# A change to a kernel

A Trainium2 kernel in Tile. Each change is traced through the code before it is run; then its result is given, and at the end why.

## The inputs

From the reference program:

~~~python
D_MODEL = 2048
BATCH = 1
SEQ = 256
DEPTH = 1
GRID_W = 64
CTX_LEN = 256
HEAD_DIM = 128
N_HEADS = D_MODEL // HEAD_DIM
N_KV_HEADS = N_HEADS // 4
WINDOW = 128
BLOCK = 128
C_CONV = D_MODEL
CONV_K = 31
FFN_HIDDEN = -(-8 * D_MODEL // (3 * 256)) * 256
ROPE_BASE = 10000.0
ALPHA = (2.0 * DEPTH) ** 0.25
BETA = (8.0 * DEPTH) ** -0.25
EPS = 1e-6
NEG_INF = -1e30
Q_COLS = N_HEADS * HEAD_DIM
KV_COLS = N_KV_HEADS * HEAD_DIM
OFF_K = Q_COLS
OFF_V = OFF_K + KV_COLS
OFF_GLU = OFF_V + KV_COLS
OFF_GATE = OFF_GLU + 2 * C_CONV
IN_COLS = OFF_GATE + 2 * D_MODEL
kernel_name = 'hybrid_gqa_conformer_dit_layer'
_first_inputs = setup_inputs
_narrow_inputs = setup_inputs
~~~

The reference program's inputs, by name, type and shape:

~~~text
x: float32 [1, 256, 2048]
c: float32 [1, 2048]
ctx: float32 [1, 256, 2048]
c_ctx: float32 [2048]
w_mod: float32 [1, 2048, 12288]
b_mod: float32 [1, 12288]
w_in: float32 [1, 2048, 11264]
attn_sink: float32 [1, 16]
conv_w: float32 [1, 31, 2048]
conv_b: float32 [1, 2048]
conv_norm_g: float32 [1, 2048]
conv_norm_b: float32 [1, 2048]
w_attn_proj: float32 [1, 2048, 2048]
w_conv_proj: float32 [1, 2048, 2048]
w_out: float32 [1, 2048, 2048]
ln1_g: float32 [1, 2048]
ln1_b: float32 [1, 2048]
w_ffn_in: float32 [1, 2048, 11264]
w_ffn_out: float32 [1, 5632, 2048]
ln2_g: float32 [1, 2048]
ln2_b: float32 [1, 2048]
~~~

## The kernel

This version passes the check below. Parts that the changes do not touch are left out, as marked.

~~~python
from contextlib import ExitStack
import numpy as np
import concourse.bass as bass
import concourse.tile as tile
from concourse import mybir
from concourse._compat import with_exitstack
F32 = mybir.dt.float32
F32R = mybir.dt.float32r
AF = mybir.ActivationFunctionType
OP = mybir.AluOpType
AX = mybir.AxisListType
ET = mybir.EngineType
PSUM = bass.MemoryType.PSUM
P = 128
SEQ = 256
D = 2048
KT = D // P
H = 16
HKV = 4
G = H // HKV
DH = 128
NK = 512
FF = 5632
NF = FF // P
TAPS = 31
PAD = TAPS // 2
GRID_W = 64
ALPHA = 2.0 ** 0.25
EPS = 1e-6
NEG = -1e30
SCALE = DH ** -0.5
OFF_K = H * DH
OFF_V = OFF_K + HKV * DH
OFF_A = OFF_V + HKV * DH
OFF_GT = OFF_A + D
OFF_GA = OFF_GT + D
OFF_GC = OFF_GA + D
LOADS = 4
HEAD_LOADS = 5
PIECES = (2, 2, 1, 1, 1)
RAWS = 3
TCKW = {}
SPLITS = 2
URGENT = 2000
BUDGET = (3.1, 2.9, 3.1, 3.1)
ROWS = (60, 35, 0, 45, 50, 70, 60, 25)
LN1_DVE = ((0, 2), ())
LN1_FROM = -1
LN1_TO = 1
LN1_MANUAL = {ET.PE, ET.SP, ET.DVE}
MANUAL = {ET.PE, ET.SP, ET.DVE}
MEMSET = 1
START_GAP = 1
ACT_TAPS = ()
Z_GAP = 4
LAST = 0
ROW_HALF = 1
EXTRA = 0.9
LATE = 5
FO_MAN = -1
LAST_COLS = ((0, 512), (512, 256), (768, 256))
OUT_COLS = (((0, 1024), (1024, 1024)), ((0, 512), (512, 512), (1024, 512), (1536, 256), (1792, 256)))
PE_ROWS = {"g1": 8}
ROW_GAP = 2
# ... lines 65 to 88 left out
def layer(ctx, tc, x, c, cx, c_ctx, w_mod, b_mod, w_in, attn_sink, conv_w, conv_b, conv_norm_g, conv_norm_b,
          w_attn_proj, w_conv_proj, w_out, ln1_g, ln1_b, w_ffn_in, w_ffn_out, ln2_g, ln2_b, consts, out):
    nc = tc.nc
    pe, act, dve, sp = nc.tensor, nc.scalar, nc.vector, nc.sync
    cp = ctx.enter_context(tc.tile_pool(name="cp", bufs=1))
    sb = ctx.enter_context(tc.tile_pool(name="sb", bufs=1))
    pp = ctx.enter_context(tc.tile_pool(name="pp", bufs=1, space=PSUM))
    ctx.enter_context(tc.manual_schedule(engines={ET.PE, ET.SP}))
    def t16(shape, name, dt=F32):
        return sb.tile(shape, dt, name=name, tag="t16", bufs=7)
    def t8(shape, name, dt=F32):
        return sb.tile(shape, dt, name=name, tag="t8", bufs=2)
    def sg(name, shape=(P, 512), dt=F32):
        return sb.tile(list(shape), dt, name=name, tag="sg", bufs=6)
    def small(n, name):
        return sb.tile([P, n], F32, name=name, tag="small" + name, bufs=2)
    def mm(name):
        return pp.tile([P, 512], F32, name=name, tag="mm", bufs=4)
    def aux(name):
        return pp.tile([P, 512], F32, name=name, tag="aux", bufs=2)
    def big(name):
        return pp.tile([P, 2, 512], F32, name=name, tag="big", bufs=1)
    flip = [0, True]
    def copy(o, i):
        flip[0] ^= 1
        if flip[0] or not flip[1]:
            act.activation(o, i, AF.Copy)
        else:
            dve.tensor_copy(o, i)
    def hi_lo(hi, lo, src):
        act.activation(hi, src, AF.Copy)
        dve.tensor_sub(lo, src, hi.bitcast(F32))
    cst = cp.tile([P, 1028], F32, name="cst")
    ident = cst[:, 0:128]
    ones = cst[:, 896:1024]
    sel = cst[:, 1024:1026]
    eps = cst[:, 1026:1027]
    rope_c = cst[:, 128:384].rearrange("p (t d) -> p t d", t=2)
    rope_s = cst[:, 384:640].rearrange("p (t d) -> p t d", t=2)
    masks = cst[:, 640:896].rearrange("p (t d) -> p t d", t=2)
    v1 = cp.tile([P, P], F32, name="v1")
    rows = lambda a: a.rearrange("o (k f) -> (o k) f", f=P)
    cc = cp.tile([32, P], F32, name="cc")
    sp.dma_start(cc[0:16], rows(c))
    sp.dma_start(cc[16:32], rows(c_ctx))
    sp.dma_start(cst[:, 0:128], consts[:, 0:128])
    act.dma_start(cst[:, 128:1028], consts[:, 128:1028])
    v2 = sb.tile([P, 4, P], F32, name="v2", tag="sg", bufs=6)
    cw_rows = conv_w.rearrange("t (k f) -> (t k) f", f=P)
    act.dma_start(v1[0:32], rows(b_mod[:, 0:2 * D]))
    act.dma_start(v2[:, 0:3, :], cw_rows[0:384].rearrange("(i p) f -> p i f", p=P))
    act.dma_start(v2[0:112, 3, :], cw_rows[384:496])
    for i, a in enumerate((conv_b, conv_norm_g, conv_norm_b, ln1_g, ln1_b)):
        act.dma_start(v1[32 + 16 * i:48 + 16 * i], rows(a))
    nsink = cp.tile([P, H], F32, name="nsink")
    sink = cp.tile([P, H], F32, name="sink")
    act.dma_start(sink, bass.AP(tensor=attn_sink.tensor, offset=attn_sink.offset, ap=[[0, P], [1, H]]))
    vT = cp.tile([P, 112], F32, name="vT")
    cwT = cp.tile([P, 496], F32, name="cwT")
    csil = cp.tile([P, KT, 32], F32, name="csil")
    ones_d = cp.tile([P, P], F32, name="ones_d")
    shv = cp.tile([P, KT, 2], F32, name="shv")
    scv = cp.tile([P, KT, 2], F32, name="scv")
    mvx = cp.tile([P, 2, 2], F32, name="mvx")
    rsx = cp.tile([P, 2], F32, name="rsx")
    mvc = cp.tile([P, 2, 2], F32, name="mvc")
    rsc = cp.tile([P, 2], F32, name="rsc")
    mod2 = cp.tile([P, 2, KT], F32, name="mod2")
    AB = cp.tile([P, 2, KT], F32, name="AB")
    conv_bT, cn_gT, cn_bT, ln1_gT, ln1_bT = (vT[:, 32 + 16 * i:48 + 16 * i] for i in range(5))
    def rstd(r, var, tmp):
        dve.tensor_scalar(tmp[0], var, EPS, None, op0=OP.add)
        act.activation(tmp[1], tmp[0], AF.Sqrt)
        dve.reciprocal(r, tmp[1])
        dve.tensor_tensor(tmp[1], r, r, OP.mult)
        dve.scalar_tensor_tensor(tmp[1], tmp[0], -0.5, tmp[1], OP.mult, OP.mult)
        dve.scalar_tensor_tensor(r, tmp[1], 1.5, r, OP.add, OP.mult)
    def row_stats(xt, mv, r, name):
        st = sb.tile([P, 2, 4, 6], F32, name="st" + name, tag="st", bufs=2)
        for t in range(2):
            for q in range(4):
                dve.bn_stats(st[:, t, q, :], xt[:, t, 512 * q:512 * (q + 1)])
            dve.bn_aggr(mv[:, t, :], st[:, t])
        tm = small(4, "rs")
        rstd(r, mv[:, :, 1], (tm[:, 0:2], tm[:, 2:4]))
    units = []
    now = [0, False]
    later = {}
    def defer(f, cost, half=0, d=1):
        if now[1]:
            later.setdefault((now[0] + d, half), []).append((f, cost))
        else:
            f()
    def run_later(half):
        t = 0
        for f, cost in later.pop((now[0], half), ()):
            f()
            t += cost
        return t
    class Unit:
        pass
    def unit(kind, src, work, post=None, shape=(P, 4, 512)):
        u = Unit()
        u.kind, u.src, u.work, u.post, u.shape = kind, src, work, post, list(shape)
        u.after, u.fill, u.extra, u.keep = [], None, 0.0, False
        units.append(u)
        return u
    def wsrc(w, k0, c0, nk=4, ncol=512):
        return w[k0 * P:(k0 + nk) * P, c0:c0 + ncol].rearrange("(k p) n -> p k n", p=P)
    def emit_load(u, i):
        if u.kind in ("call", "f"):
            u.src()
            return
        h = u.shape[1] // 2
        u.raw = []
        for n in range(2):
            raw = sb.tile([P, h, u.shape[2]], F32, name=f"raw{i}{n}", tag="raw", bufs=2 * RAWS)
            sp.dma_start(raw, u.src[:, h * n:h * n + h])
            u.raw.append(raw)
    def emit_split(u, i, half, later=False):
        nk, nc_ = u.shape[1:]
        h = max(1, nk // 2)
        a = h * half
        if half == 0:
            u.hi, u.lo = [], []
            if u.keep:
                u.both = t16([P, 2, nk, nc_], f"hl{i}", F32R)
        if u.keep:
            hi, lo = u.both[:, 0, a:a + h], u.both[:, 1, a:a + h]
        else:
            hi = sb.tile([P, h, nc_], F32R, name=f"hi{i}_{a}", tag="whi", bufs=2 * SPLITS)
            lo = sb.tile([P, h, nc_], F32R, name=f"lo{i}_{a}", tag="wlo", bufs=2 * SPLITS)
        u.hi += [hi[:, k] for k in range(h)]
        u.lo += [lo[:, k] for k in range(h)]
        src = u.raw[half]
        with tc.high_priority(offset=URGENT):
            act.activation(hi, src, AF.Copy)
            if later:
                return lambda: dve.tensor_sub(lo, src, hi.bitcast(F32))
            dve.tensor_sub(lo, src, hi.bitcast(F32))
    def mm_as(ps, xh, xl, k0, u, first, last, toks=(0, 1), nk=4, cols=None):
        for ki in range(nk):
            for i, t in enumerate(toks):
                ts = slice(P * t, P * t + P)
                a, b = xh[:, k0 + ki, ts], xl[:, k0 + ki, ts]
                f, l = first and ki == 0, last and ki == nk - 1
                outs = [(ps[i], slice(0, 512))] if cols is None else \
                    [(ps[i][n], slice(512 * j, 512 * j + 512)) for n, j in enumerate(cols)]
                for o, js in outs:
                    pe.matmul(o, a, u.hi[ki][:, js], start=f, stop=False, skip_group_check=True)
                    pe.matmul(o, a, u.lo[ki][:, js], start=False, stop=False, skip_group_check=True)
                for o, js in outs:
                    pe.matmul(o, b, u.hi[ki][:, js], start=False, stop=l, skip_group_check=True)
    def mm_ws(ps, xh, xl, k0, u, first, last):
        for ct, ki in [(ct, ki) for a in (0, 2) for ct in range(4) for ki in (a, a + 1)]:
            cs = slice(P * ct, P * ct + P)
            o = ps[ct // 2][:, 256 * (ct % 2):256 * (ct % 2) + 256]
            if True:
                k = k0 + ki
                l = last and ki == 3
                pe.matmul(o, u.hi[ki][:, cs], xh[:, k, :], start=first and ki == 0 and ct % 2 == 0, stop=False,
                          skip_group_check=True)
                pe.matmul(o, u.hi[ki][:, cs], xl[:, k, :], start=False, stop=False, skip_group_check=True)
                pe.matmul(o, u.lo[ki][:, cs], xh[:, k, :], start=False, stop=l, skip_group_check=True)
    def chunk(lst, mul, w, c0, x2, post, name, rate=0, late=False):
        st = {}
        held = []
        for q in range(4):
            def work(u, q=q):
                if q == 0:
                    st["ps"] = [mm(f"{name}{i}") for i in range(2)]
                if not late:
                    mul(st["ps"], x2[0], x2[1], 4 * q, u, q == 0, q == 3)
                    return
                held.append(u)
                mul([st["ps"][0]], x2[0], x2[1], 4 * q, u, q == 0, q == 3, (0,))
                if q == 3:
                    post(st["ps"], 0)
                    for n, i in enumerate((2, 3, 0, 1)):
                        mul([st["ps"][1]], x2[0], x2[1], 4 * i, held[i], n == 0, n == 3, (1,))
                        if n == 1:
                            env["low"] = split_next()
                            ln1_rest(0, range(4))
                            env["low"] += split_next()
                    post(st["ps"], 1)
            u = unit("w", wsrc(w, 4 * q, c0), work, (lambda: post(st["ps"])) if q == 3 and not late else None)
            u.keep = late and q < 2
            lst.append(u)
            add_rows(rate)
    class Lazy:
        def __init__(self):
            self.v = [None, None]
        def __getitem__(self, i):
            return self.v[i]
    hT, hcT, aT, yT, mT, h2T = (Lazy() for _ in range(6))
    env = {}
    def load_x(src, name):
        xt = t16([P, 2, D], name)
        for t in range(2):
            sp.dma_start(xt[:, t, :], src[P * t:P * t + P, :])
        env[name] = xt
    def norm_x(name, mv, r):
        xt = env[name]
        row_stats(xt, mv, r, name)
        for t in range(2):
            dve.tensor_scalar(xt[:, t, :], xt[:, t, :], mv[:, t, 0:1], r[:, t:t + 1], op0=OP.subtract, op1=OP.mult)
        xT = t16([P, KT, SEQ], name + "T")
        for k2 in range(KT // 2):
            ps = mm(f"{name}t{k2}").rearrange("p (k s) -> p k s", k=2)
            for i in range(2):
                for t in range(2):
                    k = 2 * k2 + i
                    pe.transpose(ps[:, i, P * t:P * t + P], xt[:, t, P * k:P * k + P], ident)
            act.activation(xT[:, 2 * k2:2 * k2 + 2, :], ps, AF.Copy)
        env[name + "T"] = xT
    def vectors():
        ps = aux("cps")
        pe.transpose(ps[:, 0:32], cc, ident[0:32, 0:32])
        dve.memset(csil, 0.0)
        act.activation(csil[:, :, 0:2], ps[:, 0:32].rearrange("p (s k) -> p k s", s=2), AF.Silu)
    def vectors2():
        ps = mm("vps")
        pe.transpose(ps[:, 0:112], v1[0:112], ident[0:112, 0:112])
        dve.tensor_copy(vT, ps[:, 0:112])
        ps = mm("vps2")
        for i in range(4):
            n = 128 if i < 3 else 112
            pe.transpose(ps[:, P * i:P * i + n], v2[0:n, i, :], ident[0:n, 0:n])
        dve.tensor_copy(cwT, ps[:, 0:496])
        dve.tensor_scalar(nsink, sink, -1.0, None, op0=OP.mult)
        dve.tensor_scalar(ones_d, ones, 1.0 / D, None, op0=OP.mult)
    def mod_head(k0, kind):
        st = {}
        c0 = (0, D)[kind] + P * k0
        def load(q):
            if f"wm{kind}" not in env:
                env[f"wm{kind}"] = t16([P, KT, 2 * P], f"wm{kind}")
            st["w"] = env[f"wm{kind}"]
            sp.dma_start(st["w"][:, 8 * q:8 * q + 8, :], wsrc(w_mod, 8 * q, c0, 8, 2 * P))
        def evac():
            st["a"] = sg(f"moda{k0}{kind}", (P, 2 * P))
            act.activation(st["a"], st["ps"][:, 0:2 * P], AF.Copy)
        def reduce():
            ps = aux(f"modr{k0}{kind}")
            for i in range(2):
                pe.matmul(ps[:, 2 * i:2 * i + 2], st["a"][:, P * i:P * i + P], sel, start=i == 0, stop=i == 1,
                          skip_group_check=True)
            ks = slice(k0, k0 + 2)
            bm = vT[:, 16 * kind + k0:16 * kind + k0 + 2].unsqueeze(2).to_broadcast([P, 2, 2])
            r = ps[:, 0:4].rearrange("p (k s) -> p k s", s=2)
            if kind == 0:
                dve.tensor_tensor(shv[:, ks, :], r, bm, OP.add)
            else:
                dve.scalar_tensor_tensor(scv[:, ks, :], r, 1.0, bm, OP.add, OP.add)
        us = []
        for q in range(2):
            def work(u, q=q):
                if q == 0:
                    st["ps"] = aux(f"mod{k0}{kind}")
                for i in range(8):
                    j = i % 4
                    pe.matmul(st["ps"][32 * j:32 * j + 32, 0:2 * P], csil[:, 8 * q + i, :], st["w"][:, 8 * q + i, :],
                              start=q == 0 and i < 4, stop=q == 1 and i >= 4, skip_group_check=True,
                              tile_position=(0, 32 * j))
            us.append(unit("f", lambda q=q: load(q), work, evac if q == 1 else None))
        return us, reduce
    def modulate(k0):
        if k0 == 0:
            hT.v = [t16([P, KT, SEQ], f"hhi", F32R), t16([P, KT, SEQ], f"hlo", F32R)]
        ks = slice(k0, k0 + 2)
        for s, src in ((1, "ctx"), (0, "x")):
            if s == 0:
                hi, lo = hT[0][:, ks, :], hT[1][:, ks, :]
            else:
                if k0 == 0:
                    env["hc"] = t8([P, 2, 2, 2, SEQ], "hc", F32R)
                hi, lo = (env["hc"][:, k0 // 2 % 2, i] for i in range(2))
            xT = env[src + "T"]
            tmp = sg(f"hm{s}{k0}", (P, 2, SEQ))
            for i in range(2):
                k = k0 + i
                dve.tensor_scalar(tmp[:, i, :], xT[:, k, :], scv[:, k, s:s + 1], shv[:, k, s:s + 1],
                                  op0=OP.mult, op1=OP.add)
            hi_lo(hi, lo, tmp)
    def rope(dst, ps, t):
        v = ps.rearrange("p (h d) -> p h d", h=G)
        dv = dst.rearrange("p (h d) -> p h d", h=G)
        cb = rope_c[:, t, :].unsqueeze(1).to_broadcast([P, G, DH])
        dve.tensor_tensor(dv, v, cb, OP.mult)
        t2 = sg("rope")
        pv = ps.rearrange("p (h a f e) -> p h a f e", h=G, a=2, f=2)
        tv = t2.rearrange("p (h a f e) -> p h a f e", h=G, a=2, f=2)
# ... lines 381 to 384 left out
        dve.tensor_add(dst, dst, t2)
    pieces = []
    def run_pieces(n):
        for _ in range(min(n, len(pieces))):
            pieces.pop(0)()
    def kv_piece(u, k0, i, kind, s):
        k = k0 + i
        if s == 0:
            if k == 0:
                env[f"kv{kind}"] = [mm(f"kv{kind}{t}") for t in range(2)]
            ps, f, l = env[f"kv{kind}"], k == 0, k == KT - 1
            hi, lo = hT[0][:, k, :], hT[1][:, k, :]
        else:
            if i == 0:
                b = env["kvb"] = big(f"kvc{k0}{kind}")
            b = env["kvb"]
            ps, f, l = [b[:, 0, :], b[:, 1, :]], i == 0, i == 1
            hi, lo = (env["hc"][:, k0 // 2 % 2, z, i, :] for z in range(2))
        cs = slice(512 * kind, 512 * kind + 512)
        for t in range(2):
            ts = slice(P * t, P * t + P)
            pe.matmul(ps[t], hi[:, ts], u.hi[i][:, cs], start=f, stop=False, skip_group_check=True)
            pe.matmul(ps[t], hi[:, ts], u.lo[i][:, cs], start=False, stop=False, skip_group_check=True)
            pe.matmul(ps[t], lo[:, ts], u.hi[i][:, cs], start=False, stop=l, skip_group_check=True)
        if s == 1 and i == 1:
            if "kx" not in env:
                env["kx"] = t8([P, 2, 2, 512], "kx")
                kv = t16([P, 4096], "kvt")
                env["kT"] = kv[:, 0:2048].rearrange("p (h k) -> p h k", h=HKV)
                env["v"] = kv[:, 2048:4096].rearrange("p (k f) -> p k f", k=4)
            dst = env["kx"][:, 1] if kind == 0 else env["v"][:, 2:4, :]
            if k0 == 0:
                copy(dst, b)
            else:
                dve.tensor_add(dst, b, dst)
    def kv_unit(k0):
        order = ((0, 1), (0, 0), (1, 1), (1, 0))
        def work(u):
            for kind, s in order:
                for i in range(2):
                    pieces.append(lambda kind=kind, s=s, i=i: kv_piece(u, k0, i, kind, s))
        return unit("w", wsrc(w_in, k0, OFF_K, 2, 1024), work, shape=(P, 2, 1024))
    def kv_rope():
        kr = env["kr"] = env["kx"][:, 0]
        env["kc"] = env["kx"][:, 1]
        for t in range(2):
            act.activation(env["v"][:, t, :], env["kv1"][t], AF.Copy)
        for t in range(2):
            rope(kr[:, t, :], env["kv0"][t], t)
    def kv_finish():
        flip[1] = False
        for s, src in enumerate((env["kr"], env["kc"])):
            for t in range(2):
                ps = aux(f"kt{s}{t}").rearrange("p (h k) -> p h k", h=HKV)
                for h in range(HKV):
                    pe.transpose(ps[:, h, :], src[:, t, DH * h:DH * h + DH], ident)
                copy(env["kT"][:, :, 256 * s + P * t:256 * s + P * t + P], ps)
    def q_post(j, ps):
        if j == 0:
            s1, s2 = t16([P, 4096], "scr1"), t8([P, 2048], "scr2")
            env["p"] = s1[:, 0:2048].rearrange("p (h k) -> p h k", h=G)
            env["pT"] = s1[:, 2048:4096].rearrange("p (k q) -> p k q", k=4)
            env["qT"] = s2[:, 0:1024].rearrange("p (h s) -> p h s", h=G)
            env["qr"] = s2[:, 1024:2048].rearrange("p (t f) -> p t f", t=2)
            env["at"] = t16([P, H, SEQ], "at")
        for t in range(2):
            defer(lambda t=t: rope(env["qr"][:, t, :], ps[t], t), 2.4, 1)
    def q_transpose():
        for h2 in range(2):
            ps = aux("qt").rearrange("p (h s) -> p h s", h=2)
            for i in range(2):
                for t in range(2):
                    h = 2 * h2 + i
                    pe.transpose(ps[:, i, P * t:P * t + P], env["qr"][:, t, DH * h:DH * h + DH], ident)
            copy(env["qT"][:, 2 * h2:2 * h2 + 2, :], ps)
    def scores(j, b, h2):
        ps = big(f"s{j}{b}{h2}")
        p = env["p"]
        for i in range(2):
            pe.matmul(ps[:, i, :], env["qT"][:, 2 * h2 + i, P * b:P * b + P], env["kT"][:, j, :], start=True, stop=True)
        sm = small(10, "sm")
        ks = slice(P * (1 - b), P * (1 - b) + P)
        h0 = G * j + 2 * h2
        def first():
            dve.tensor_tensor(ps[:, :, ks], ps[:, :, ks], masks[:, b, :].unsqueeze(1).to_broadcast([P, 2, P]), OP.add)
            dve.tensor_reduce(sm[:, 0:2], ps, axis=AX.X, op=OP.max)
            dve.scalar_tensor_tensor(sm[:, 2:4], sm[:, 0:2], -SCALE, nsink[:, h0:h0 + 2], OP.mult, OP.min)
            dve.tensor_add(sm[:, 4:6], sink[:, h0:h0 + 2], sm[:, 2:4])
            for i in range(2):
                act.activation(p[:, 2 * h2 + i, :], ps[:, i, :], AF.Exp, bias=sm[:, 2 + i:3 + i], scale=SCALE,
                               accum_out=sm[:, 6 + i:7 + i])
            act.activation(sm[:, 4:6], sm[:, 4:6], AF.Exp)
        def second():
            dve.tensor_add(sm[:, 6:8], sm[:, 6:8], sm[:, 4:6])
            dve.reciprocal(sm[:, 8:10], sm[:, 6:8])
            for i in range(2):
                act.activation(p[:, 2 * h2 + i, :], p[:, 2 * h2 + i, :], AF.Copy, scale=sm[:, 8 + i:9 + i])
        defer(first, 1.9)
        defer(second, 0.2, 0, 2)
    def p_transpose(h2):
        for h in (2 * h2, 2 * h2 + 1):
            ps = aux(f"pt{h}").rearrange("p (k q) -> p k q", k=4)
            for kt in range(4):
                pe.transpose(ps[:, kt, :], env["p"][:, h, P * kt:P * kt + P], ident)
            copy(env["pT"][:, :, P * h:P * h + P], ps)
    def p_values(j, b):
        ps = mm("pv")
        for kt in range(4):
            pe.matmul(ps, env["v"][:, kt, DH * j:DH * j + DH], env["pT"][:, kt, :], start=kt == 0, stop=kt == 3)
        pv = ps.rearrange("p (h q) -> p h q", h=G)
        hs, qs = slice(G * j, G * j + G), slice(P * b, P * b + P)
        copy(env["at"][:, hs, qs], pv)
    def split_attn():
        aT.v = [t16([P, H, SEQ], "ahi", F32R), t16([P, H, SEQ], "alo", F32R)]
        for q in range(4):
            ks = slice(4 * q, 4 * q + 4)
            defer(lambda ks=ks: hi_lo(aT[0][:, ks, :], aT[1][:, ks, :], env["at"][:, ks, :]), 1.15, q % 2, 1 + q // 2)
    rows_start = {}
    def mod_row(name, c0):
        n = PE_ROWS.get(name, 0)
        def place(k):
            k -= KT - n
            return k // (n // 4), 4 - n // 4 + k % (n // 4)
        def start():
            acc = t8([P, D], name)
            env[name] = acc
            (nc.gpsimd if MEMSET else dve).memset(acc, 0.0)
            act.dma_start(acc[0:1, :], b_mod[:, c0:c0 + D])
        rows_start[name] = start
        def work(u, k):
            acc = env[name]
            for n in range(2):
                a = acc[:, D // 2 * n:D // 2 * n + D // 2]
                dve.scalar_tensor_tensor(a, u.raw[n].rearrange("p a b -> p (a b)"), csil[:, k, 0:1], a, OP.mult,
                                         OP.add)
        def work_pe(u, k):
            j, q = place(k)
            ps = aux(f"{name}p{k}")
            for i in range(4):
                pe.matmul(ps[32 * i:32 * i + 32, :], csil[:, 4 * q + i, :], u.raw[i // 2][:, i % 2, :], start=True, stop=True,
                          skip_group_check=True, tile_position=(0, 32 * i))
            a = env[name][:, 512 * j:512 * j + 512]
            defer(lambda: dve.tensor_add(a, ps, a), 0.6)
        def make(k):
            if k >= KT - n:
                j, q = place(k)
                return unit("p", wsrc(w_mod, 4 * q, c0 + 512 * j), lambda u: work_pe(u, k))
            return unit("m", w_mod[k * P:(k + 1) * P, c0:c0 + D].rearrange("p (a b) -> p a b", a=4),
                        lambda u: work(u, k))
        return make
    def mod_bcast(name):
        acc = env[name]
        def piece(j):
            ps = aux(name + f"b{j}")
            js = slice(512 * j, 512 * j + 512)
            pe.matmul(ps, ones, acc[:, js], start=True, stop=True)
            act.activation(acc[:, js], ps, AF.Copy)
        return [lambda j=j: piece(j) for j in range(4)]
    def mod_cols(name, dst):
        acc = env[name]
        def piece(j):
            ps = aux(name + f"c{j}").rearrange("p (k s) -> p k s", k=4)
            for i in range(4):
                k = 4 * j + i
                pe.transpose(ps[:, i, :], acc[:, P * k:P * k + P], ident)
            defer(lambda: dve.tensor_reduce(dst[:, 4 * j:4 * j + 4], ps, axis=AX.X, op=OP.add), 0.6)
        return [lambda j=j: piece(j) for j in range(4)]
    end_of_slot = []
    env["glu_done"] = 0
    def gt_post(j, ps):
        env[f"sg{j}"] = []
        for i in range(2):
            s = sg(f"gt{j}{i}")
            act.activation(s, ps[i], AF.Sigmoid)
            env[f"sg{j}"].append(s)
# ... lines 560 to 568 left out
        def mul():
            for i in range(2):
                dve.tensor_tensor(u[:, 2 * i:2 * i + 2, PAD:PAD + SEQ], ps[i].rearrange("p (k s) -> p k s", k=2),
                                  env[f"sg{j}"][i].rearrange("p (k s) -> p k s", k=2), OP.mult)
            env["glu_done"] = j + 1
        defer(mul, 1.2)
    def conv(j):
        y, u, k0 = env["y"], env["u"][j % 3], 4 * j
        taps = list(range(TAPS))
        held = None
        while taps or held:
# ... lines 580 to 592 left out
            if taps:
                tap = taps.pop(0)
                for ct in range(4):
# ... lines 596 to 602 left out
                    yield 0.4
    def col_sum(src, t):
        for i in range(2):
            ks = slice(4 * i, 4 * i + 4)
            dve.tensor_add(t[:, ks, :], src[:, ks, :], src[:, 8 + 4 * i:12 + 4 * i, :])
            yield 1.14
        for n in (4, 2, 1):
            dve.tensor_add(t[:, 0:n, :], t[:, 0:n, :], t[:, n:2 * n, :])
            yield 0.06 + 0.27 * n
    def col_mean(t, name):
        ps = aux(name)[:, 0:SEQ]
        pe.matmul(ps, ones_d, t[:, 0, :], start=True, stop=True)
        env[name] = ps
# ... lines 616 to 650 left out
        def scale(q):
            ks = slice(4 * q, 4 * q + 4)
            dve.tensor_tensor(y[:, ks, :], y[:, ks, :], r.unsqueeze(1).to_broadcast([P, 4, SEQ]), OP.mult)
            for k in range(4 * q, 4 * q + 4):
                act.activation(y[:, k, :], y[:, k, :], AF.Silu, bias=cn_bT[:, k:k + 1], scale=cn_gT[:, k:k + 1])
# ... lines 656 to 667 left out
    def run_background(budget):
        credit[0] = min(credit[0] + budget, budget + 1)
        while credit[0] > 0:
            cost = next(bg, None)
            if cost is None:
                credit[0] = 0.0
                return
            credit[0] -= cost
    def finish_background():
        for _ in bg:
            for f in end_of_slot:
                f()
            end_of_slot.clear()
    def ap_post(j, ps):
        if j == 0:
            env["m1"] = t16([P, KT, SEQ], "m1")
        for i in range(2):
            def mul(i=i, ks=slice(4 * j + 2 * i, 4 * j + 2 * i + 2)):
                dve.tensor_tensor(env["m1"][:, ks, :].rearrange("p k s -> p (k s)"), ps[i], env[f"sga{j}"][i], OP.mult)
            defer(mul, 0.6)
    def gc_post(j, ps):
        if j == 0:
            env["gc"] = t16([P, KT, SEQ], "gc")
        for i in range(2):
            ks = slice(4 * j + 2 * i, 4 * j + 2 * i + 2)
            act.activation(env["gc"][:, ks, :].rearrange("p k s -> p (k s)"), ps[i], AF.Sigmoid)
# ... lines 694 to 697 left out
            def merge(i=i, ks=slice(4 * j + 2 * i, 4 * j + 2 * i + 2)):
                g = env["gc"][:, ks, :].rearrange("p k s -> p (k s)")
                m = env["m1"][:, ks, :].rearrange("p k s -> p (k s)")
                dve.tensor_tensor(g, ps[i], g, OP.mult)
                dve.tensor_add(m, m, g)
            def parts(ks=slice(4 * j + 2 * i, 4 * j + 2 * i + 2)):
                hi_lo(mT[0][:, ks, :], mT[1][:, ks, :], env["m1"][:, ks, :])
            defer(merge, 1.2, 0)
            defer(parts, 0.6, 1)
    def reload_x():
        load_x(x, "z")
    def renorm_x():
        z = env["z"]
        for t in range(2):
            defer(lambda t=t: dve.tensor_scalar(z[:, t, :], z[:, t, :], mvx[:, t, 0:1], rsx[:, t:t + 1],
                                                op0=OP.subtract, op1=OP.mult), 1.2, t, Z_GAP)
    def residual(z, c0, nc_, ps, g, t, st=None, alpha=ALPHA):
        js = slice(c0, c0 + nc_)
        tmp = sg(f"res{t}", (P, nc_))
        dve.tensor_tensor(tmp, ps, g[:, js], OP.mult)
        if alpha is None:
            dve.tensor_add(z[:, t, js], z[:, t, js], tmp)
        else:
            dve.scalar_tensor_tensor(z[:, t, js], z[:, t, js], alpha, tmp, OP.mult, OP.add)
        if st is not None:
            w = D // st.shape[2]
            for q in range(c0 // w, (c0 + nc_) // w):
                dve.bn_stats(st[:, t, q, :], z[:, t, w * q:w * q + w])
    def wo_post(j, ps, t=None):
        if j == 0:
            env["st1"] = sb.tile([P, 2, 4, 6], F32, name="st1", tag="st", bufs=2)
        if t is None:
            for i in range(2):
                defer(lambda i=i: residual(env["z"], 512 * j, 512, ps[i], env["g1"], i, env["st1"]), 1.8, i)
        else:
            residual(env["z"], 512 * j, 512, ps[t], env["g1"], t, env["st1"])
            ln1(t)
    def aggr(st, t):
        mv, r, tm = small(2, "mv"), small(1, "r"), small(2, "rs1")
        dve.bn_aggr(mv, st[:, t])
        rstd(r, mv[:, 1:2], (tm[:, 0:1], tm[:, 1:2]))
        return mv, r
    def ln1(t):
        z = env["z"]
        mv, r = aggr(env["st1"], t)
        if t == 0:
            h2T.v = [t16([P, KT, SEQ], "h2hi", F32R), t16([P, KT, SEQ], "h2lo", F32R)]
        for q in range(4):
            hs = slice(512 * q, 512 * q + 512)
            dve.tensor_scalar(z[:, t, hs], z[:, t, hs], mv[:, 0:1], r, op0=OP.subtract, op1=OP.mult)
        if t == 1:
            for q in range(4):
                env["low"].pop(0)()
                ln1_rest(1, (q,))
# ... lines 752 to 770 left out
    def ab():
        dve.scalar_tensor_tensor(AB[:, 0, :], mod2[:, 1, :], 1.0, ln1_gT, OP.add, OP.mult)
        dve.scalar_tensor_tensor(AB[:, 1, :], mod2[:, 1, :], 1.0, ln1_bT, OP.add, OP.mult)
        dve.tensor_add(AB[:, 1, :], AB[:, 1, :], mod2[:, 0, :])
        env["ab"] = True
    def bcast_rows(a, b, name):
        t = t16([P, 2, D], name)
        for i, s in enumerate((a, b)):
            act.dma_start(t[:, i, :], bass.AP(tensor=s.tensor, offset=s.offset, ap=[[0, P], [1, D]]))
        env[name] = t
    def x_new(t):
        z, l = env["z"], env["ln1"]
        dve.tensor_tensor(z[:, t, :], z[:, t, :], l[:, 0, :], OP.mult)
        dve.tensor_tensor(z[:, t, :], z[:, t, :], l[:, 1, :], OP.add)
    def hidden(k):
        return env["hid"][k // KT][:, k % KT, :]
    def fg_post(j, ps):
        if j == 0:
            env["hid"] = [t16([P, KT, SEQ], f"hid{i}") for i in range(3)]
        env[f"sgf{j}"] = []
        for i in range(2):
            s = sg(f"fg{j}{i}")
            act.activation(s, ps[i], AF.Silu)
            env[f"sgf{j}"].append(s)
    def fu_post(j, ps):
        for i in range(2):
            k = 4 * j + 2 * i
            o = env["hid"][k // KT][:, k % KT:k % KT + 2, :].rearrange("p k s -> p (k s)")
            dve.tensor_tensor(o, ps[i], env[f"sgf{j}"][i], OP.mult)
    def ffn_out_unit(hf, q):
        nq = NF // 2
        first, last, late = q == 0, q == nq - 1, hf == 1 and q >= nq - LATE
        k = 2 * q
        def work(u):
            if first:
                if hf == 0:
                    env["fo0"] = [[mm(f"fo0{t}{j}") for j in range(2)] for t in range(2)]
                else:
                    b = big("fo1")
                    env["fo1"] = [[b[:, 0, :], b[:, 1, :]], [aux("fo10"), aux("fo11")]]
            fo = env[f"fo{hf}"]
            if late:
                i = q - (nq - LATE)
                if i == 0:
                    env["held"] = []
                    env["hr"] = [t8([P, 2, 4, SEQ], "hr0", F32R)]
                if i == 2:
                    env["hr"].append(t16([P, 2, 2 * LATE - 4, SEQ], "hr1", F32R))
                b, n = (env["hr"][0], 2 * i) if i < 2 else (env["hr"][1], 2 * i - 4)
                hr = [b[:, s, n:n + 2, :] for s in range(2)]
            else:
                hr = [sg(f"hr{hf}{q}{i}", (P, 2, SEQ), F32R) for i in range(2)]
            hi_lo(hr[0], hr[1], env["hid"][k // KT][:, k % KT:k % KT + 2, :])
            if not late:
                if hf == 1 and q == nq - LATE - 1:
                    mm_as(fo[:1], hr[0], hr[1], 0, u, False, False, (0,), nk=2, cols=(0, 1))
                    mm_as([[fo[1][0]]], hr[0], hr[1], 0, u, False, False, (1,), nk=2, cols=(0,))
                    mm_as([[fo[1][1]]], hr[0], hr[1], 0, u, False, True, (1,), nk=2, cols=(1,))
                    return
                mm_as(fo, hr[0], hr[1], 0, u, first, last, nk=2, cols=(0, 1))
                return
            env["held"].append((u, hr))
            if i == 1:
                residual(env["z"], 1536, 512, fo[1][1], env["g2"], 1)
            mm_as(fo[:1], hr[0], hr[1], 0, u, first, last, (0,), nk=2, cols=(0, 1))
            if last:
                for j in range(2):
                    fo_res(1, 0, j)
                ln2(0)
                for c0, n in LAST_COLS:
                    cs = slice(c0, c0 + n)
                    o = fo[1][0] if c0 == 0 else mm(f"fol{c0}")[:, 0:n]
                    for v, h in env["held"]:
                        for ki in range(2):
                            ts = slice(P, 2 * P)
                            f, l = c0 > 0 and v is env["held"][0][0] and ki == 0, v is u and ki == 1
                            pe.matmul(o, h[0][:, ki, ts], v.hi[ki][:, cs], start=f, stop=False,
                                      skip_group_check=True)
                            pe.matmul(o, h[0][:, ki, ts], v.lo[ki][:, cs], start=False, stop=False,
                                      skip_group_check=True)
                            pe.matmul(o, h[1][:, ki, ts], v.hi[ki][:, cs], start=False, stop=l,
                                      skip_group_check=True)
                    residual(env["z"], 1024 + c0, n, o, env["g2"], 1, env["st2"], ALPHA if c0 == 0 else None)
                ln2(1)
        u = unit("w", wsrc(w_ffn_out, k, 1024 * hf, 2, 1024), work, shape=(P, 2, 1024))
        u.keep = late and q < nq - 2
        return u
    def fo_res(hf, t, j):
        if "st2" not in env:
            env["st2"] = sb.tile([P, 2, 8, 6], F32, name="st2", tag="st2", bufs=1)
        residual(env["z"], 1024 * hf + 512 * j, 512, env[f"fo{hf}"][t][j], env["g2"], t, env["st2"])
    def ln2(t):
# ... lines 863 to 865 left out
        def first(q):
            hs = slice(512 * q, 512 * q + 512)
            dve.scalar_tensor_tensor(z[:, t, hs], z[:, t, hs], mv[:, 0:1], l[:, 0, hs], OP.subtract, OP.mult)
        dve.bn_aggr(mv, env["st2"][:, t])
        dve.tensor_scalar(a, mv[:, 1:2], EPS, None, op0=OP.add)
        act.activation(b, a, AF.Sqrt)
        first(0)
        dve.reciprocal(r, b)
# ... lines 874 to 889 left out
    def plan_start(name):
        plan.extend([rows_start[name]] + [None] * START_GAP)
        due[1] = len(plan)
    plan_start("g1")
    def add_rows(rate):
        due[0] += rate
        due[1] -= 1
        if plan:
            f = plan.pop(0)
            if f:
                units[-1].after.append(f)
        if due[0] >= 100 and due[1] < 0 and rows_left and (rows_left[0][0] != "g2" or "ffn" in env):
            due[0] -= 100
            n, k = rows_left.pop(0)
            rows_make[n](k)
            if k == KT - 1:
                if n == "g1":
                    plan_start("sh2")
                plan.extend([None] * ROW_GAP + [lambda f=f, n=n: later_done(n, f) for f in range(5)])
                if n in ("sh2", "sc2"):
                    plan_start("sc2" if n == "sh2" else "g2")
    pieces_of = {}
    def later_done(n, i):
        if n not in pieces_of:
            pieces_of[n] = rows_done[n]()
        if i < len(pieces_of[n]):
            pieces_of[n][i]()
    def call(f):
        return unit("call", lambda: None, lambda u: f())
    call(vectors)
    unit("call", lambda: load_x(x, "x"), lambda u: None)
    unit("call", lambda: load_x(cx, "ctx"), lambda u: vectors2())
    call(lambda: norm_x("x", mvx, rsx))
    for gi in range(KT // 2):
        us, red0 = mod_head(2 * gi, 0)
        if gi == 0:
            call(lambda: norm_x("ctx", mvc, rsc))
        us1, red1 = mod_head(2 * gi, 1)
        us = us + us1
        for i, u in enumerate(us):
            u.after.append(lambda i=i: run_pieces(PIECES[i]))
        us1[0].after.append(red0)
        def end(gi=gi, red1=red1):
            run_pieces(PIECES[4])
            red1()
            run_pieces(100)
            modulate(2 * gi)
        call(end)
        kv_unit(2 * gi)
    HEAD = len(units)
    call(lambda: run_pieces(100))
    call(kv_rope)
    call(lambda: dve.memset(csil[:, :, 1:2], 0.0))
    glu, qs, pairs, gcu, cpu, wou, ffn, fo = ([] for _ in range(8))
    def glu_chunk(j, rate):
        chunk(glu, mm_ws, w_in, OFF_GT + 512 * j, hT, lambda ps: gt_post(j, ps), f"gt{j}", rate)
        chunk(glu, mm_ws, w_in, OFF_A + 512 * j, hT, lambda ps: a_post(j, ps), f"a{j}", rate)
    for j in range(3):
        glu_chunk(j, ROWS[min(j, 1)])
    for j in range(4):
        chunk(qs, mm_as, w_in, 512 * j, hT, lambda ps, j=j: q_post(j, ps), f"q{j}", ROWS[2])
    glu_chunk(3, ROWS[2])
    def ga(j):
        chunk(pairs, mm_ws, w_in, OFF_GA + 512 * j, hT, lambda ps: gt_post(f"a{j}", ps), f"ga{j}", ROWS[3])
    def ap(j):
        chunk(pairs, mm_ws, w_attn_proj, 512 * j, aT, lambda ps: ap_post(j, ps), f"ap{j}", ROWS[3])
    for f, j in ((ga, 0), (ap, 0), (ga, 1), (ap, 1), (ga, 2), (ap, 2), (ga, 3), (ap, 3)):
        f(j)
    for j in range(4):
        chunk(gcu, mm_ws, w_in, OFF_GC + 512 * j, hT, lambda ps, j=j: gc_post(j, ps), f"gc{j}", ROWS[4])
    for j in range(4):
        if j == 3:
            unit("call", lambda: load_x(x, "z"), lambda u: renorm_x())
        chunk(cpu, mm_ws, w_conv_proj, 512 * j, yT, lambda ps, j=j: cp_post(j, ps), f"cp{j}", ROWS[5])
    for j in range(4):
        chunk(wou, mm_as, w_out, 512 * j, mT, lambda ps, t=None, j=j: wo_post(j, ps, t), f"wo{j}", ROWS[6],
              late=j == 3)
    assert rows_left[0] == ("g2", 0) , (rows_left[0], due)
    env["ffn"], due[0] = True, 0
    for j in range(11):
        chunk(ffn, mm_ws, w_ffn_in, 512 * j, h2T, lambda ps, j=j: fg_post(j, ps), f"fg{j}", ROWS[7] if j else 0)
        chunk(ffn, mm_ws, w_ffn_in, FF + 512 * j, h2T, lambda ps, j=j: fu_post(j, ps), f"fu{j}", ROWS[7] if j else 0)
    for hf in range(2):
        for q in range(NF // 2):
            fo.append(ffn_out_unit(hf, q))
    glu[0].after.append(kv_finish)
    seq = qs + glu[24:] + pairs
    todo = [[] for _ in range(32)]
# ... lines 978 to 985 left out
    for u, t in zip(seq, todo):
        for n, f, a in sorted(t, key=lambda x: x[0]):
            u.after.append(lambda f=f, a=a: f(*a))
            u.extra += (3.5, 1.7, 1.8, 1.8)[n]
    seq[24].after.append(split_attn)
    for us, n in ((glu[8:24], 0), (qs + glu[24:], 1), (pairs, 2), (gcu, 3)):
        for u in us:
            u.fill = n
    pairs[-1].after.append(lambda: env.update(ap_done=True))
    gcu[-1].after.append(lambda: finish_background())
    ffn[8].after.append(lambda: bcast_rows(ln1_g, ln1_b, "ln1"))
    ffn[16].after.append(lambda: x_new(0))
    ffn[18].after.append(lambda: x_new(1))
    fo[1].after.append(lambda: bcast_rows(ln2_g, ln2_b, "ln2"))
    for i in range(4):
        fo[NF // 2 + 1 + 2 * i].after.append(lambda i=i: fo_res(0, i // 2, i % 2))
    state = {"split": 0}
    def split_next():
        n = state["split"]
        state["split"] += 1
        return [emit_split(units[n], n, h, True) for h in range(2)]
    loaded = ahead = 0
    mid = ExitStack()
    for i, u in enumerate(units):
        if u is glu[8] and MANUAL:
            mid.enter_context(tc.manual_schedule(engines=MANUAL))
            now[1] = True
        if u is (cpu[0], wou[0], wou[12], ffn[0])[LAST] and MANUAL:
            mid.close()
            now[1] = False
            for h in sorted(later):
                for f, _ in later[h]:
                    f()
            later.clear()
        if u is wou[LN1_FROM]:
            mid.enter_context(tc.manual_schedule(engines=LN1_MANUAL))
        if u is ffn[LN1_TO]:
            mid.close()
        if u is fo[FO_MAN]:
            mid.enter_context(tc.manual_schedule(engines=LN1_MANUAL))
        while loaded < len(units) and (loaded <= i or ahead < (HEAD_LOADS if loaded < HEAD else LOADS)):
            emit_load(units[loaded], loaded)
            ahead += units[loaded].kind != "call"
            loaded += 1
        ahead -= u.kind != "call"
        split = max(state["split"], i)
        halves = []
        while u is not wou[-1] and split < loaded and (u.kind not in "mp" or not now[1]) and (
                sum(v.kind == "w" for v in units[i:split]) < SPLITS if now[1] else split < i + SPLITS):
            if units[split].kind == "w":
                halves += [(units[split], split, 0), (units[split], split, 1)]
            split += 1
        state["split"] = split
        spent = 0.0
        for h in range(2):
            for v in halves[:1] if h == 0 else halves[1:]:
                emit_split(*v)
            if u.kind == "w":
                spent += run_later(h)
            if h == ROW_HALF and now[1] and u.kind == "w" and i + 1 < loaded and units[i + 1].kind == "m":
                units[i + 1].work(units[i + 1])
                units[i + 1].work = lambda u: None
                spent += 2.3
        if u.fill is not None:
            fill[0] = u.fill
            run_background(BUDGET[u.fill] + u.extra * EXTRA - spent)
        with tc.high_priority(offset=0 if u.kind == "m" else URGENT):
            u.work(u)
            if u.post:
                u.post()
            for f in u.after + end_of_slot:
                f()
            end_of_slot.clear()
        now[0] += u.kind == "w"
    mid.close()
_INS = ['x', 'c', 'ctx', 'c_ctx', 'w_mod', 'b_mod', 'w_in', 'attn_sink', 'conv_w', 'conv_b', 'conv_norm_g',
        'conv_norm_b', 'w_attn_proj', 'w_conv_proj', 'w_out', 'ln1_g', 'ln1_b', 'w_ffn_in', 'w_ffn_out', 'ln2_g',
        'ln2_b']
_OUT = (SEQ, D)
def kernel(**inputs):
# ... lines 1066 to 1069 left out
    for name in _INS:
        a = np.ascontiguousarray(inputs[name])
        a = a.reshape(a.shape[1:]) if a.ndim == 3 else a.reshape(1, -1) if a.ndim == 1 else a
        arrays[f"in_{name}_dram"] = a
        args.append(nc.dram_tensor(f"in_{name}_dram", a.shape, F32, kind="ExternalInput").ap())
    arrays["consts_dram"] = constants()
    args.append(nc.dram_tensor("consts_dram", arrays["consts_dram"].shape, F32, kind="ExternalInput").ap())
    args.append(nc.dram_tensor("out_0_dram", _OUT, F32, kind="ExternalOutput").ap())
# ... lines 1078 to 1082 left out
~~~

## The check

Each version is built for the chip and then run in the instruction-level simulator with its race detector on. The run must end, and the outputs must be finite and agree with the reference within bounds. A version can fail by a data race, a semaphore race, a deadlock, NaN or inf, wrong values, a read of memory that it has not written, or a refusal by the build. The simulator fills memory that was never written with NaN and refuses most reads of bytes that still belong to an earlier tile. Tile gives a tile its slot at its first write; tiles of one tag take their slots in the order in which the code first writes them, while other ready work may be reordered; a deadlock over slots is found when the kernel is built.

## Change 1, to the kernel above

~~~diff
--- before.py
+++ after.py
@@ -37,7 +37,11 @@
 OFF_GC = OFF_GA + D
 LOADS = 4
 HEAD_LOADS = 5
-PIECES = (2, 2, 1, 1, 1)
+HEAD_SPLIT = 3
+HEAD_MAN = 1
+PIECES = {0: (2, 2, 2, 1, 1), 1: (0, 0, 1, 1, 1)}
+FIRST_RUN = 4
+CTX_AT = 1
 RAWS = 3
 TCKW = {}
 SPLITS = 2
@@ -133,16 +137,9 @@
     sp.dma_start(cc[16:32], rows(c_ctx))
     sp.dma_start(cst[:, 0:128], consts[:, 0:128])
     act.dma_start(cst[:, 128:1028], consts[:, 128:1028])
-    v2 = sb.tile([P, 4, P], F32, name="v2", tag="sg", bufs=6)
-    cw_rows = conv_w.rearrange("t (k f) -> (t k) f", f=P)
-    act.dma_start(v1[0:32], rows(b_mod[:, 0:2 * D]))
-    act.dma_start(v2[:, 0:3, :], cw_rows[0:384].rearrange("(i p) f -> p i f", p=P))
-    act.dma_start(v2[0:112, 3, :], cw_rows[384:496])
-    for i, a in enumerate((conv_b, conv_norm_g, conv_norm_b, ln1_g, ln1_b)):
-        act.dma_start(v1[32 + 16 * i:48 + 16 * i], rows(a))
     nsink = cp.tile([P, H], F32, name="nsink")
     sink = cp.tile([P, H], F32, name="sink")
-    act.dma_start(sink, bass.AP(tensor=attn_sink.tensor, offset=attn_sink.offset, ap=[[0, P], [1, H]]))
+    act.dma_start(v1[0:32], rows(b_mod[:, 0:2 * D]))
     vT = cp.tile([P, 112], F32, name="vT")
     cwT = cp.tile([P, 496], F32, name="cwT")
     csil = cp.tile([P, KT, 32], F32, name="csil")
@@ -308,9 +305,23 @@
         act.activation(csil[:, :, 0:2], ps[:, 0:32].rearrange("p (s k) -> p k s", s=2), AF.Silu)
     def vectors2():
         ps = mm("vps")
-        pe.transpose(ps[:, 0:112], v1[0:112], ident[0:112, 0:112])
-        dve.tensor_copy(vT, ps[:, 0:112])
-        ps = mm("vps2")
+        pe.transpose(ps[:, 0:32], v1[0:32], ident[0:32, 0:32])
+        dve.tensor_copy(vT[:, 0:32], ps[:, 0:32])
+    def load_vectors():
+        v2 = env["v2"] = sb.tile([P, 4, P], F32, name="v2", tag="sg", bufs=6)
+        cw_rows = conv_w.rearrange("t (k f) -> (t k) f", f=P)
+        for i, a in enumerate((conv_b, conv_norm_g, conv_norm_b, ln1_g, ln1_b)):
+            act.dma_start(v1[16 * i:16 * i + 16], rows(a))
+        act.dma_start(v2[:, 0:3, :], cw_rows[0:384].rearrange("(i p) f -> p i f", p=P))
+        act.dma_start(v2[0:112, 3, :], cw_rows[384:496])
+        act.dma_start(sink, bass.AP(tensor=attn_sink.tensor, offset=attn_sink.offset, ap=[[0, P], [1, H]]))
+    def vectors3():
+        ps = aux("vps3")
+        pe.transpose(ps[:, 0:80], v1[0:80], ident[0:80, 0:80])
+        dve.tensor_copy(vT[:, 32:112], ps[:, 0:80])
+    def vectors4():
+        v2 = env["v2"]
+        ps = aux("vps2")
         for i in range(4):
             n = 128 if i < 3 else 112
             pe.transpose(ps[:, P * i:P * i + n], v2[0:n, i, :], ident[0:n, 0:n])
@@ -352,11 +363,12 @@
                               tile_position=(0, 32 * j))
             us.append(unit("f", lambda q=q: load(q), work, evac if q == 1 else None))
         return us, reduce
-    def modulate(k0):
-        if k0 == 0:
+    def modulate(k0, srcs=(1, 0)):
+        if hT[0] is None:
             hT.v = [t16([P, KT, SEQ], f"hhi", F32R), t16([P, KT, SEQ], f"hlo", F32R)]
         ks = slice(k0, k0 + 2)
-        for s, src in ((1, "ctx"), (0, "x")):
+        for s in srcs:
+            src = ("x", "ctx")[s]
             if s == 0:
                 hi, lo = hT[0][:, ks, :], hT[1][:, ks, :]
             else:
@@ -417,13 +429,23 @@
                 copy(dst, b)
             else:
                 dve.tensor_add(dst, b, dst)
+    def kv_pieces(u, k0, order):
+        for kind, s in order:
+            for i in range(2):
+                pieces.append(lambda kind=kind, s=s, i=i: kv_piece(u, k0, i, kind, s))
     def kv_unit(k0):
-        order = ((0, 1), (0, 0), (1, 1), (1, 0))
         def work(u):
-            for kind, s in order:
-                for i in range(2):
-                    pieces.append(lambda kind=kind, s=s, i=i: kv_piece(u, k0, i, kind, s))
+            if k0 == 0:
+                env["kv0u"] = u
+                kv_pieces(u, 0, ((0, 0), (1, 0)))
+                run_pieces(FIRST_RUN)
+            else:
+                kv_pieces(u, k0, ((0, 1), (0, 0), (1, 1), (1, 0)))
         return unit("w", wsrc(w_in, k0, OFF_K, 2, 1024), work, shape=(P, 2, 1024))
+    def start_ctx():
+        norm_x("ctx", mvc, rsc)
+        modulate(0, (1,))
+        kv_pieces(env["kv0u"], 0, ((0, 1), (1, 1)))
     def kv_rope():
         kr = env["kr"] = env["kx"][:, 0]
         env["kc"] = env["kx"][:, 1]
@@ -918,24 +940,31 @@
         return unit("call", lambda: None, lambda u: f())
     call(vectors)
     unit("call", lambda: load_x(x, "x"), lambda u: None)
-    unit("call", lambda: load_x(cx, "ctx"), lambda u: vectors2())
-    call(lambda: norm_x("x", mvx, rsx))
+    call(lambda: (norm_x("x", mvx, rsx), vectors2()))
     for gi in range(KT // 2):
         us, red0 = mod_head(2 * gi, 0)
-        if gi == 0:
-            call(lambda: norm_x("ctx", mvc, rsc))
         us1, red1 = mod_head(2 * gi, 1)
         us = us + us1
+        if gi == 1:
+            at = units.index(us[CTX_AT])
+            call(start_ctx)
+            units.insert(at, units.pop())
         for i, u in enumerate(us):
-            u.after.append(lambda i=i: run_pieces(PIECES[i]))
+            u.after.append(lambda i=i, n=PIECES.get(gi, PIECES[0]): run_pieces(n[i]))
         us1[0].after.append(red0)
         def end(gi=gi, red1=red1):
-            run_pieces(PIECES[4])
+            run_pieces(PIECES.get(gi, PIECES[0])[4])
             red1()
-            run_pieces(100)
-            modulate(2 * gi)
+            modulate(2 * gi, (0,) if gi == 0 else (1, 0))
+        if gi == 2:
+            us[0].after.append(load_vectors)
+        if gi == 4:
+            us[0].after.append(vectors3)
+            us[2].after.append(vectors4)
         call(end)
         kv_unit(2 * gi)
+        if gi == 0:
+            unit("call", lambda: load_x(cx, "ctx"), lambda u: None)
     HEAD = len(units)
     call(lambda: run_pieces(100))
     call(kv_rope)
@@ -1006,7 +1035,11 @@
         return [emit_split(units[n], n, h, True) for h in range(2)]
     loaded = ahead = 0
     mid = ExitStack()
+    if HEAD_MAN:
+        mid.enter_context(tc.manual_schedule(engines=MANUAL))
     for i, u in enumerate(units):
+        if i == HEAD and HEAD_MAN:
+            mid.close()
         if u is glu[8] and MANUAL:
             mid.enter_context(tc.manual_schedule(engines=MANUAL))
             now[1] = True
@@ -1030,8 +1063,8 @@
         ahead -= u.kind != "call"
         split = max(state["split"], i)
         halves = []
-        while u is not wou[-1] and split < loaded and (u.kind not in "mp" or not now[1]) and (
-                sum(v.kind == "w" for v in units[i:split]) < SPLITS if now[1] else split < i + SPLITS):
+        while u is not wou[-1] and split < (min(loaded, HEAD) if i < HEAD - 1 else loaded) and (u.kind not in "mp" or not now[1]) and (
+                sum(v.kind == "w" for v in units[i:split]) < SPLITS if now[1] else split < i + (SPLITS if i >= HEAD else HEAD_SPLIT)):
             if units[split].kind == "w":
                 halves += [(units[split], split, 0), (units[split], split, 1)]
             split += 1
~~~

### Trace

1. Hunks in order.
- Constants: `HEAD_SPLIT = 3`, `HEAD_MAN = 1`, a `PIECES` dict, `FIRST_RUN = 4`, `CTX_AT = 1`.
- Set-up: the `v2`, vector-row and `sink` loads leave the start. `v1[0:32]` still gets `b_mod`.
- `vectors2` shrinks to 32 rows. New are `load_vectors` (`sg` tile `v2`, rows 0:80 of `v1`, `sink`), `vectors3` and `vectors4` (tag `aux`).
- `modulate` takes `srcs` and tests `hT[0] is None`.
- `kv_pieces` is new. `kv_unit(0)` queues only the x pieces and runs four at once. `start_ctx` holds `norm_x("ctx")`, `modulate(0, (1,))` and the ctx pieces.
- Head loop: the ctx load moves after `kv_unit(0)`, `start_ctx` goes before the second unit of gi=1, and `end` loses `run_pieces(100)`.
- Main loop: the head becomes manual on PE, SP and DVE; the split window becomes 3, capped at `HEAD`.

2. Unit order by hand: 0 `vectors`, 1 load x, 2 `norm_x("x")` plus `vectors2`, 3 to 6 the four "f" units of gi=0, 7 `end(0)`, 8 `kv_unit(0)`, 9 load ctx, 10 first unit of gi=1, 11 `start_ctx`, 12 to 14 the rest of gi=1, 15 `end(1)`, 16 `kv_unit(2)`. `units.index(us[CTX_AT])` is 11 when computed, and `units.insert(at, units.pop())` puts the call there.

3. Does a `wm0` or `wm1` reload precede, in code order, the matmuls that read the old half? With `HEAD_LOADS` 5, i=0 loads through unit 8. At i=4 unit 9 (ctx) and unit 10 (`wm0`, q=0) load; the reader of that half was unit 3. At i=5 unit 12 loads, whose reader was unit 4; at i=6 unit 13, reader 5; at i=7 unit 14, reader 6. For gi=2, unit 17 loads at i=11, reader 10. Every load follows its reader, so the contents are right.

4. Tag `t16`, 7 slots, in first-write order: x, wm0, wm1, xT, ctx, hhi, hlo, ctxT, kvt. x is finished after unit 2, freeing a slot for ctxT; ctx is finished after its transposes, freeing one for kvt. The live set wm0, wm1, xT, hhi, hlo, ctxT, kvt is exactly 7, so this tag holds.

5. Vector rows: are they written before use? `vT[:, 0:32]` comes from `vectors2` at unit 2, before the first `reduce` after unit 5. `v1[0:80]` is written in `load_vectors` (gi=2) and read in `vectors3` (gi=4) into `vT[:, 32:112]`, the columns that the `conv_bT` to `ln1_bT` views name. `sink` is loaded before `vectors4` reads it for `nsink`. `v2` keeps one of six `sg` slots from gi=2 to gi=4; slots come from a free pool, leaving five for `moda` and `hm` tiles. No missing write here.

6. Piece counts. Unit 8 appends four pieces and runs four. Unit 11 appends four ctx pieces; `PIECES[1]` runs 0, 0, 1, 1 and 1, leaving one. `kv_unit(2)` adds eight, so nine are pending at gi=2, eight run, and one with s=0 stays. The leftover of gi=1 reads `hc[:, 0]` while `modulate(2)` writes `hc[:, 1]`. The `whi` and `wlo` tags hold two units: `kv_unit(4)` splits at the last "f" unit of gi=2, after the final piece of unit 0 ran at that group's first unit. These close.

7. `modulate(0, (1,))`: `hc` is made because `k0 == 0` in the s=1 branch, and `hT` already exists from `end(0)`. `shv` and `scv` for columns 0:2 were written by `red0` and `red1` of gi=0. Operands exist under those names.

8. PSUM tag `mm`: `tag="mm", bufs=4`. Who holds it at unit 11? At unit 8, `run_pieces(FIRST_RUN)` executes pieces (0,0) i=0, (0,0) i=1, (1,0) i=0, (1,0) i=1. In `kv_piece`, with s == 0 and k == 0, `env[f"kv{kind}"] = [mm(f"kv{kind}{t}") for t in range(2)]` makes kv00 and kv01 for kind 0, then kv10 and kv11 for kind 1. All four are written at once by matmuls with start=True. They accumulate through k = 15 (`l = k == KT - 1`), and are last read in `kv_rope`, `act.activation(env["v"][:, t, :], env["kv1"][t], AF.Copy)` and `rope(kr[:, t, :], env["kv0"][t], t)`. That is unit HEAD+1.

9. Does anything between unit 8 and HEAD+1 ask for another `mm` tile? Unit 11 runs `norm_x("ctx", mvc, rsc)`, unchanged by the diff: `ps = mm(f"{name}t{k2}").rearrange(...)`, for k2 = 0 to 7, each first written by `pe.transpose(ps[:, i, P * t:P * t + P], ...)`. At k2 = 0 this is a fifth live tile on a tag with four slots. Its first write needs a slot released, and a release waits for all accessors of a kv tile, the last in `kv_rope`.

10. Could that release come earlier by reordering? PE is manual, by the outer `manual_schedule(engines={ET.PE, ET.SP})` and again by `HEAD_MAN`. So the ctx transposes stand on PE ahead of the kv matmuls for k = 2 to 15. Those matmuls cannot issue until the transposes do, the transposes cannot issue until `kv_rope` has read the sums, and `kv_rope` needs those matmuls. Data closes the cycle too: ctxT feeds `hc`, and the ctx pieces precede later ones.

11. Could a spare bank break it? The tags are mm 4, aux 2 and big 2 banks: eight, all that PSUM has per partition, as the Trainium skill's PSUM page states. Tags do not lend slots to one another anyway. In the earlier order, `norm_x("ctx")` stood in gi=0 before any kv piece, so its eight tiles cycled while the tag was free; the move takes that away.

12. Remaining places. `mid.close()` at i == HEAD and re-entry at `glu[8]` use an emptied ExitStack, which is legal. The split cap at `HEAD` keeps `glu[0]` from being split before HEAD+2. `vps3` and `vps2` use `aux`, whose tiles are short-lived in the head. Parts of `conv` and `rope` are left out; the cycle does not rest on them.

13. Weighing: every other changed place closes. The cycle over the four `mm` slots exists on every schedule, since PE order is fixed and all four accumulators stay live across the ctx transposes. A deadlock over slots is found while the kernel is built, before any value could be wrong. The forecast is a deadlock.

Verdict before the run: it deadlocks (chance of passing: 3 in 100).

### Result

The version deadlocked.

~~~text
DeadlockException: Deadlock detected!
Tile ctxt0_310 (needed by I-311, InstMatmult from kernel.py::298) is waiting for a slot of tag 'mm' of pool 'pp' (bufs=4); all of that tag's slots are held by kv00_247, kv01_248, kv10_261, kv11_262.
If the tiles on a line above must be live at the same time, raise bufs= for their tag or give some of them another tag.
  line 1111, in kernel: with tile.TileContext(nc, **TCKW) as tc:
~~~

## Trying a fix

Steps 8 to 10 found this fault. ctxt0_310 is the fifth `mm` tile; kv00_247, kv01_248, kv10_261 and kv11_262 hold bufs=4 until `kv_rope`. The ctx transposes need a slot under another tag, since PSUM has no bank left for a larger `mm`.

~~~diff
--- before.py
+++ after.py
@@ -292,5 +292,5 @@
         xT = t16([P, KT, SEQ], name + "T")
         for k2 in range(KT // 2):
-            ps = mm(f"{name}t{k2}").rearrange("p (k s) -> p k s", k=2)
+            ps = (aux if name == "ctx" else mm)(f"{name}t{k2}").rearrange("p (k s) -> p k s", k=2)
             for i in range(2):
                 for t in range(2):
~~~

At unit 11 only the projection sum begun by unit 10 stays live in `aux`, so the eight ctx tiles can cycle through its other slot, each released by its ACT copy. That copy depends on no kv sum. The shape matches and the bank total is unchanged. The four kv accumulators keep `mm`. What remains is a second fault that the deadlock hid, in piece order, the `raw` or `whi` slots near `HEAD`, or left-out lines; the recount finds none. Chance of passing: 85 in 100.

The patched version passed the check.

The run confirms that with the ctx transposes off `mm` the build finishes and the outputs pass; the patched version was not run on a chip. The patch cures the fault for the check and keeps the whole change. The ctx tiles give up rotation over several slots for the one free in `aux`. "need a slot under another tag" is too strong: `norm_x("ctx", mvc, rsc)` before the first kv piece would also avoid this deadlock, though it gives up the later start of the ctx work.

## Why change 1 failed

The rule that decides is the code's `bufs=4` for the tag `mm`, together with Tile's release of a slot only after the tile's last accessor. PE order is manual, so the transposes cannot let later kv matmuls pass. Before the change `norm_x("ctx", mvc, rsc)` stood in gi=0, ahead of every kv piece, so its eight tiles came and went before any kv accumulator existed.

On a chip. The build stops while the instructions are being ordered, so no program exists and nothing reaches a chip.

The trace in hindsight. Steps 8 to 10 decided it, and the message bears out their count of the holders.

Step 12 is false in its cause: "The split cap at `HEAD` keeps `glu[0]` from being split before HEAD+2". The cap applies only for i < HEAD-1, where the window i + 3 reaches at most unit HEAD, a call, while `glu[0]` is unit HEAD+3. The window itself keeps it out, and the cap changes no split there.

Step 10 is also false in "Data closes the cycle too". The kv matmuls with s == 0 read `hT` and the split weights, and neither is computed from `ctxT` or `hc`. That the ctx pieces precede later ones is PE order, so the fixed order closes the cycle, as the rest of the step says.

The first build stopped before the slot counts of steps 4 and 6 could matter. The patched version leaves those tags and the piece order as they were and passed, which agrees with both counts. The decision rested on no left-out lines.

To carry over. When a change starts long-lived tiles earlier, or moves other work past their start, count the tiles of their tag that are live until the last reader, and look for any new tile of that tag written in between. The build deadlocks when the live tiles fill the tag's `bufs` and their last accessors wait for the new tile, be it through data, through other slots or through the fixed order of an engine.
